# A change to a kernel

A Trainium2 kernel in raw Bass. Each change is traced through the code before it is run; then its result is given, and at the end why.

## The inputs

From the reference program:

~~~python
D_MODEL = 1024
BATCH = 1
SEQ = 1024
DEPTH = 2
HEAD_DIM = 64
N_MIXERS = 4
HEADS_PER_MIXER = D_MODEL // (N_MIXERS * HEAD_DIM)
GROUP_WIDTH = HEADS_PER_MIXER * HEAD_DIM
MIX_WIDTH = N_MIXERS * GROUP_WIDTH
BLOCK = 128
NORM_EPS = 1e-6
MLA_Q_RANK = 192
MLA_KV_RANK = 128
MLA_NOPE = 32
MLA_ROPE = 32
MLA_V = HEAD_DIM
ROPE_BASE = 10000.0
DILATED_PAIRS = ((128, 1), (512, 4), (2048, 16))
DIL_ALIGN = BLOCK * 16
SWA_WINDOW = 128
SWA_KV_HEADS = 2
SWA_GROUP = HEADS_PER_MIXER // SWA_KV_HEADS
N_GROUPS = 4
EXPERTS_PER_GROUP = 8
N_EXPERTS = N_GROUPS * EXPERTS_PER_GROUP
TOP_K = 2
D_EXPERT = 256
EXPERT_BLOCK = 128
IN_SPLITS = (MLA_Q_RANK, MLA_KV_RANK, MLA_ROPE, 3 * GROUP_WIDTH, 3 * GROUP_WIDTH, HEADS_PER_MIXER, GROUP_WIDTH, 2 * SWA_KV_HEADS * HEAD_DIM)
IN_WIDTH = sum(IN_SPLITS)
kernel_name = 'hybrid_headgroup_mla_dilated_fox_swa_hmoe'
_drawn_inputs = setup_inputs
def setup_inputs(seed: int = 0) -> dict:
    key = jax.random.key(seed)
    ks = jax.random.split(key, 20)
    def nrm(k, shape, scale):
        return jax.random.normal(k, shape, jnp.float32) * scale
    def gain(k, shape):
        return 1.0 + 0.02 * jax.random.normal(k, shape, jnp.float32)
    H = HEADS_PER_MIXER
    return {
        'x': nrm(ks[0], (BATCH, SEQ, D_MODEL), 1.0),
        'norm1_g': gain(ks[1], (DEPTH, D_MODEL)),
        'w_in': nrm(ks[2], (DEPTH, D_MODEL, IN_WIDTH), D_MODEL ** -0.5),
        'mla_gcq': gain(ks[3], (DEPTH, MLA_Q_RANK)),
        'mla_gckv': gain(ks[4], (DEPTH, MLA_KV_RANK)),
        'mla_wuq': nrm(ks[5], (DEPTH, MLA_Q_RANK, H * (MLA_NOPE + MLA_ROPE)), MLA_Q_RANK ** -0.5),
        'mla_wukv': nrm(ks[6], (DEPTH, MLA_KV_RANK, H * (MLA_NOPE + MLA_V)), MLA_KV_RANK ** -0.5),
        'qk_gq': gain(ks[7], (DEPTH, N_MIXERS, HEAD_DIM)),
        'qk_gk': gain(ks[8], (DEPTH, N_MIXERS, HEAD_DIM)),
        'fox_bf': 2.0 + 0.5 * jax.random.normal(ks[9], (DEPTH, H), jnp.float32),
        'sink': nrm(ks[10], (DEPTH, H), 0.5),
        'w_o': nrm(ks[11], (DEPTH, MIX_WIDTH, D_MODEL), 0.5 * MIX_WIDTH ** -0.5),
        'norm2_g': gain(ks[12], (DEPTH, D_MODEL)),
        'w_rg': nrm(ks[13], (DEPTH, D_MODEL, N_GROUPS), D_MODEL ** -0.5),
        'b_rg': nrm(ks[14], (DEPTH, N_GROUPS), 0.01),
        'w_re': nrm(ks[15], (DEPTH, D_MODEL, N_EXPERTS), D_MODEL ** -0.5),
        'b_re': nrm(ks[16], (DEPTH, N_EXPERTS), 0.01),
        'w1': nrm(ks[17], (DEPTH, N_EXPERTS, D_MODEL, D_EXPERT), D_MODEL ** -0.5),
        'w3': nrm(ks[18], (DEPTH, N_EXPERTS, D_MODEL, D_EXPERT), D_MODEL ** -0.5),
        'w2': nrm(ks[19], (DEPTH, N_EXPERTS, D_EXPERT, D_MODEL), D_EXPERT ** -0.5),
    }
def setup_inputs(seed=0):
    import zlib
    import numpy as np
    out = dict(_drawn_inputs(seed))
    spreads = {}
    factors = {'norm1_g': 2.763,
     'mla_gcq': 6.918,
     'mla_gckv': 5.742,
     'qk_gq': 3.596,
     'qk_gk': 4.575,
     'sink': 8.0}
    for name, (base, spread) in spreads.items():
        noise = np.random.default_rng([zlib.crc32(name.encode()), seed]).standard_normal(out[name].shape)
        drawn = base * np.exp(spread * noise) if base else spread * noise
        out[name] = jnp.asarray(drawn.astype(out[name].dtype))
    for name, factor in factors.items():
        out[name] = (out[name] * factor).astype(out[name].dtype)
    return out
~~~

## The kernel

This version passes the check below. Parts that the changes do not touch are left out, as marked.

~~~python
import itertools
from contextlib import ExitStack
import concourse.bass as bass
from concourse import mybir
ALU = mybir.AluOpType
ACT = mybir.ActivationFunctionType
AX = mybir.AxisListType
F32 = mybir.dt.float32
I32 = mybir.dt.int32
U32 = mybir.dt.uint32
P = 128
EPS = 1e-6
NEG = -1e30
HD = 64
HEADS = 4
MIXERS = 4
# ... lines 17 to 25 left out
        self.sem, self.per_pass = sem, per_pass
    def at(self, done, k):
        return done * self.per_pass + k
def trunk(nc, ins, consts, scratch, out):
    x_in = ins["x"]
    _, SEQ, D = x_in.shape
    L = ins["w_o"].shape[0]
    NT = SEQ // P
    KT = D // P
# ... lines 35 to 47 left out
    with ctx:
# ... lines 49 to 58 left out
        ident, ones, upto, before = (fixed[:, n * P:(n + 1) * P] for n in range(4))
        iota = fixed[:, 4 * P:5 * P]
        after = itertools.accumulate((5 * P, NT * NROPE, 1, 2 * NT, 1, 1))
# ... lines 62 to 88 left out
        s.NT = NT
# ... lines 90 to 133 left out
        s.before = before
# ... lines 135 to 168 left out
        attend_sems = attend_signals(s)
# ... lines 170 to 176 left out
        s.attend_sems = attend_sems
# ... lines 178 to 180 left out
        for layer in range(L):
            with nc.Block() as block:
                project(nc, s, project_sems, layer, block)
                attend(nc, s, attend_sems, layer, block)
# ... lines 185 to 193 left out
def keep_busy(pe, s, bank, count, cols=512):
# ... lines 195 to 206 left out
def load_w_in(sp, s, g, layer, chunks=range(len(CHUNKS))):
# ... lines 208 to 213 left out
    NT = s.NT
# ... lines 215 to 255 left out
def load_y(sp, s, g, t):
# ... lines 257 to 259 left out
    for a, b, place in ((0, 768, outer), (768, 1024, inner)):
        sp.dma_start(place, rows[:, :, a:b]).then_inc(g.x[t % 2].sem, 16)
def project(nc, s, g, layer, block):
    P_, NT, KT = P, s.NT, s.KT
    D = s.D
    x_t = [s.r_tile[:, j * 1024:(j + 1) * 1024] for j in range(2)]
# ... lines 266 to 284 left out
    def blockfn(block):
        @block.sync
        def _(sp):
            def load_turned(t):
                sp.dma_start(uT_flat[t % 2], ins["x_turned"][t]).then_inc(g.ux[t % 2].sem, 16)
            if layer == 0:
# ... lines 291 to 293 left out
                sp.dma_start(x_t[1], s.x_f[P:2 * P]).then_inc(g.x[1].sem, 16)
# ... lines 295 to 300 left out
            for t in range(NT):
                j = t % 2
                if layer > 0:
                    sp.wait_ge(g.xa.sem, g.xa.at(layer - 1, 4 * (t + 1)))
                    sp.dma_start(s.out_f[t * P:(t + 1) * P], x_t[j]).then_inc(g.xs[j].sem, 16)
                if t + 2 < NT and layer == 0:
                    sp.wait_ge(g.x_sq.sem, g.x_sq.at(0, t + 1))
                    sp.dma_start(x_t[j], s.x_f[(t + 2) * P:(t + 3) * P]).then_inc(g.x[j].sem, 16)
                    sp.wait_ge(g.mm.sem, g.mm.at(0, 6 * (t + 1)))
                    load_turned(t + 2)
                elif t + 2 < NT:
# ... lines 312 to 316 left out
                    sp.dma_start(x_t[j], s.h_dram[(t + 2) * P:(t + 3) * P]).then_inc(g.x[j].sem, 16)
# ... lines 318 to 378 left out
        def _(act):
# ... lines 380 to 391 left out
            def tile(i, j, last):
                t = 2 * i + j
                def evac(c):
# ... lines 395 to 406 left out
                    if c == 4:
                        nc.scalar.activation(s.fg[:, t, :], bk[b][:, 384:388], ACT.Copy,
                                             scale=s.rx[:, j, 2:3]).then_inc(g.mo.sem, 1)
                    nc.scalar.activation(dst, bk[b][:, 0:(384 if c == 4 else CHUNKS[c])], ACT.Copy,
                                         scale=s.rx[:, j, 2:3]).then_inc(g.mo.sem, 1)
# ... lines 412 to 433 left out
                for n in range(3):
                    q = 64 if n == 1 else P
                    nc.scalar.activation(latT[j][0:q, n, :], bk[5][0:q, n * P:(n + 1) * P], ACT.Copy,
                                         scale=s.gain_lat[0:q, n:n + 1]).then_inc(g.lo.sem, 1)
# ... lines 438 to 451 left out
        def _(dve):
            dve.wait_ge(g.small.sem, g.small.at(layer, 16))
            nc.vector.memset(s.junk[:, 2:3], 0.0).then_inc(g.ao.sem, 1)
            def add_rows(i, j):
                t = 2 * i + j
                dve.wait_ge(g.x[j].sem, x_loads(s, layer, i))
                for n, (a, b, place) in enumerate(y_places(s, t)):
                    if n >= 2:
                        dve.wait_ge(g.xa.sem, g.xa.at(layer - 1, 4 * t + n - 1))
                    nc.vector.tensor_tensor(x_t[j][:, a:b], x_t[j][:, a:b], place, ALU.add).then_inc(g.xa.sem, 1)
# ... lines 462 to 545 left out
        def _(pool):
# ... lines 547 to 552 left out
            def scale(t, m):
                n = 8 if m < 3 else 6
                heads = pm[m][:, t, 0:HD * n].rearrange("p (h c) -> p h c", c=HD)
                nc.gpsimd.tensor_tensor(heads, heads, bcast(s.rs[:, t, 8 * m:8 * m + n].unsqueeze(2), [P, n, HD]),
                                        ALU.mult).then_inc(g.sc.sem, 1)
            def rotate(t):
# ... lines 559 to 563 left out
                x1, x2 = hv[:, :, 32:48], hv[:, :, 48:64]
# ... lines 565 to 571 left out
                nc.gpsimd.tensor_tensor(x2, rot[:, 2], rot[:, 3], ALU.add).then_inc(g.rope.sem, 1)
# ... lines 573 to 595 left out
PAIRS = MIXERS * HEADS // 2
MIXER_OF = (1, 0, 2, 3)
# ... lines 598 to 607 left out
        self.bank, self.at = bank, at
# ... lines 609 to 614 left out
        self.items, at = [], 0
# ... lines 616 to 620 left out
        self.both = any(x.nk > 512 for x in self.items)
        self.slot = i % 3
        self.groups = [(g, min(4, at - g)) for g in range(0, at, 4)]
def plan_steps(nt):
    steps = []
    for pair in range(PAIRS):
# ... lines 627 to 630 left out
        for k, b in enumerate(blocks):
            steps.append(Step(len(steps), pair, k, b, k == len(blocks) - 1))
    return steps
def plan_ring(steps):
    ring = [("qk", (0, q), "va"[q % 2]) for q in range(4)]
    for st in steps:
# ... lines 637 to 642 left out
    ring.append(("norm", (PAIRS - 1, 1), "a"))
# ... lines 644 to 653 left out
def heads_at(st):
    if st.pair + 1 == PAIRS:
# ... lines 656 to 659 left out
def attend_signals(s):
    sig = s.counted
    NT = s.NT
    steps = plan_steps(NT)
    ring = plan_ring(steps)
    n = len(steps)
# ... lines 666 to 669 left out
    g.lw = sig("earlier_keys_biased", sum(it.qb > 0 for st in steps if st.m == 2 for it in st.items))
# ... lines 671 to 673 left out
    g.wo = sig("w_o_loaded", 16)
    g.lg = sig("logits_done", n)
    g.mx = sig("logits_biased", sum(len(st.items) for st in steps))
    g.nf = sig("sink_floors", sum(len(st.items) for st in steps if st.window) // 2)
    g.ex = sig("weights_ready", sum(len(st.items) for st in steps))
# ... lines 679 to 684 left out
    g.rd = sig("denominators_inverted", 2 * PAIRS)
    g.dw = sig("denominators_stored", 16 * 2 * PAIRS)
    g.dr = [sig(f"denominators_spread{j}", 32 * PAIRS) for j in range(2)]
    g.cw = sig("gate_sums_stored", 16)
    g.cu = [sig(f"gate_sums_spread{h}", 16) for h in range(HEADS)]
    g.on = sig("heads_out", 2 * PAIRS)
    g.nm = sig("heads_normalised", 2 * PAIRS)
    return g
def attend(nc, s, g, layer, block):
    NT, SEQ = s.NT, s.SEQ
# ... lines 695 to 697 left out
    steps = plan_steps(NT)
    ring = plan_ring(steps)
    ring_at = {(kind, key): n for n, (kind, key, _) in enumerate(ring)}
# ... lines 701 to 706 left out
    def spread_to(n):
        if n >= 2 * PAIRS - 4:
# ... lines 709 to 730 left out
    def last_of(pair):
        return sum(st.pair <= pair for st in steps)
    def items_to(i):
        return sum(len(st.items) for st in steps[:i + 1])
    def step_of(pair, qb):
        return next(st for st in steps if st.pair == pair and qb in st.qbs)
# ... lines 737 to 740 left out
        sem = g.ra if who == "a" else g.rv
# ... lines 742 to 744 left out
    def groups_done(i, who):
        n = ring_at["w", (i, len(steps[i].groups) - 1)]
        return emptied(n, who)
    def spread_denominators(sp, pair, half):
# ... lines 749 to 753 left out
        if n >= 2:
            sp.wait_ge(g.nm.sem, g.nm.at(layer, n - 1))
# ... lines 756 to 758 left out
    def normalise(pool, pair, half):
# ... lines 760 to 763 left out
        nc.gpsimd.tensor_tensor(mine, mine, spread_to(n).rearrange("p (t n) -> p t n", n=P),
                                ALU.mult).then_inc(g.nm.sem, 1)
    s.spread_denominators, s.normalise = spread_denominators, normalise
    @block.sync
    def _(sp):
# ... lines 769 to 776 left out
        for st in steps:
# ... lines 778 to 783 left out
            if st.k == 0 and st.pair == 4:
                sp.wait_ge(g.pv.sem, g.pv.at(layer, last_of(3)))
                sp.dma_start(s.w_o, s.ins["w_o"][layer].rearrange("(k p) n -> p k n", p=P)).then_inc(g.wo.sem, 16)
# ... lines 787 to 798 left out
    def _(pe):
# ... lines 800 to 839 left out
        def logits(st):
# ... lines 841 to 847 left out
            for n, qb in enumerate(st.qbs):
# ... lines 849 to 867 left out
        def values(st):
# ... lines 869 to 873 left out
            for n, qb in enumerate(st.qbs):
# ... lines 875 to 890 left out
        for i in range(AHEAD):
            logits(steps[i])
        for st in steps:
            if st.i + AHEAD < len(steps):
                logits(steps[st.i + AHEAD])
            for n in range(len(st.groups)):
                transpose_weights(st, n)
            if st.i > 0:
                values(steps[st.i - 1])
# ... lines 900 to 907 left out
        values(steps[-1])
        turn_denominators(PAIRS - 1, 1)
    @block.gpsimd
    def _(pool):
# ... lines 912 to 918 left out
        for st in steps:
            for pair, half in norm_at(st):
                if 2 * pair + half < 2 * PAIRS - 2:
# ... lines 922 to 927 left out
    def _(act):
        act.wait_ge(gp.gq.sem, gp.gq.at(layer, 1))
        for q in (1, 3):
            a, half = q // 2, q % 2
            act.wait_ge(g.tp.sem, g.tp.at(layer, q + 1))
            nc.scalar.activation((qT, kT)[a][0][:, 512 * half:512 * half + 512], ring_bank("qk", (0, q)), ACT.Copy,
                                 scale=s.gain_qk[:, MIXERS * a + MIXER_OF[0]:MIXERS * a + MIXER_OF[0] + 1]).then_inc(
                                     g.ra.sem, 1)
        def forget_gates():
# ... lines 937 to 939 left out
            nc.scalar.activation(s.fox[:, 1], s.fox[:, 1], ACT.Exp, scale=-1.0).then_inc(g.fxa.sem, 1)
            act.wait_ge(g.fxa.sem, g.fxa.at(layer, 2))
            nc.scalar.activation(s.fox[:, 2], s.fox[:, 1], ACT.Ln, bias=s.ones[:, 0:1]).then_inc(g.fxa.sem, 1)
        def exponentials(st):
            x = st.pair % 2
            for n, it in enumerate(st.items):
# ... lines 946 to 951 left out
                nc.scalar.activation(p, p, ACT.Exp, bias=top, scale=-1.0,
# ... lines 953 to 985 left out
        for i in range(AHEAD):
            exponentials(steps[i])
        for st in steps:
            for n in range(0, len(st.groups), 2):
                weights_out(st, n)
                if n == 0 and st.i + AHEAD < len(steps):
                    exponentials(steps[st.i + AHEAD])
# ... lines 993 to 999 left out
        heads_done(PAIRS - 1, 1)
    @block.vector
    def _(dve):
# ... lines 1003 to 1009 left out
        def forget_and_max(st):
            x = st.pair % 2
            lower = [it for it in st.items if it.qb > 0]
            for it in lower:
                at, nk = 512 * it.bank, it.nk - P
                nc.vector.tensor_tensor_reduce(
                    out=weights[st.slot][:, it.at * P:it.at * P + nk],
                    in0=s.bank_pairs[it.j][:, at:at + nk], in1=cum_keys[x][it.j][:, 0:nk], scale=1.0, scalar=3e38,
                    op0=ALU.add, op1=ALU.min, accum_out=floor[:, x, it.j, it.qb:it.qb + 1]).then_inc(g.lw.sem, 1)
            if lower:
                done = sum(it.qb > 0 for sp_ in steps[:st.i + 1] if sp_.m == 2 for it in sp_.items)
                dve.wait_ge(g.lw.sem, g.lw.at(layer, done))
            for it in st.items:
                at, nk = 512 * it.bank, it.nk - P
                nc.vector.tensor_tensor_reduce(
                    out=weights[st.slot][:, it.at * P + nk:it.at * P + nk + P],
                    in0=s.bank_pairs[it.j][:, at + nk:at + nk + P], in1=cum_diag[x][it.j][:, nk:nk + P], scale=1.0,
                    scalar=floor[:, x, it.j, it.qb:it.qb + 1] if it.qb > 0 else 3e38,
                    op0=ALU.add, op1=ALU.min, accum_out=negmax[:, x, it.j, it.qb:it.qb + 1]).then_inc(g.mx.sem, 1)
        def bias_and_max(st):
# ... lines 1030 to 1039 left out
            if st.i >= 3:
                last = ring_at["w", (st.i - 3, len(steps[st.i - 3].groups) - 1)]
# ... lines 1042 to 1045 left out
            for n, it in enumerate(st.items):
                at = 512 * it.bank
                nc.vector.tensor_tensor_reduce(
                    out=weights[st.slot][:, it.at * P:(it.at + it.nb) * P],
                    in0=s.bank_pairs[it.j][:, at:at + it.nk], in1=tab(st, it), scale=1.0, scalar=3e38,
# ... lines 1051 to 1101 left out
        for i in range(AHEAD):
            bias_and_max(steps[i])
        for st in steps:
# ... lines 1105 to 1107 left out
            if st.i + AHEAD < len(steps):
                bias_and_max(steps[st.i + AHEAD])
# ... lines 1110 to 1117 left out
        invert(PAIRS - 1, 1)
# ... lines 1119 to 1130 left out
SETS = 7
# ... lines 1132 to 1136 left out
def plan_units(experts_n):
# ... lines 1138 to 1154 left out
    left_by = {r: max(n for n, u in enumerate(units) if r in u.ranks) for r in needed}
    place = {r: (c, 0) for c, r in enumerate(needed[:SETS])}
    first_loads, todo = [(c, r) for c, r in enumerate(needed[:SETS])], needed[SETS:]
    for n, u in enumerate(units):
        u.sets, u.loads = [place[r] for r in u.ranks], []
        for r in u.ranks:
            if left_by[r] == n and todo:
                c, use = place[r]
                place[todo[0]] = (c, use + 1)
# ... lines 1164 to 1167 left out
def route_signals(s):
    sig = s.counted
    NT, E = s.NT, s.E
# ... lines 1171 to 1174 left out
    g.wo = sig("output_projected", NT - 2 * SQUARES)
    g.tc = sig("weights_combined", 4)
    g.sc = sig("rows_combined", 4 * SQUARES)
    g.pp = sig("pair_products", 7 * SQUARES)
    g.fc = sig("first_products_copied", SQUARES)
    g.su = sig("pair_sums", SUMS * SQUARES)
# ... lines 1181 to 1191 left out
    g.pl = sig("place_steps", PLACE_STEPS * NT)
    g.tb = sig("slots_summed", NT)
    g.gd = sig("gate_differences", 2 * NT)
    g.ge = sig("gate_exps", 2 * NT)
# ... lines 1196 to 1240 left out
def weight_sets(s, last_layer):
    n13, n2 = s.KT * 2 * s.F, s.F // P * s.D
    n = n13 + n2
    at = s.KT * s.coff[-1] + s.KT * CHUNKS[-1] - 2 * n
# ... lines 1245 to 1248 left out
    tiles = whole(s.r_tile[:, s.NT * s.D - n:s.NT * s.D])
# ... lines 1250 to 1252 left out
    return [middle, low, split, after_w_o, beside, *((top, tiles) if last_layer else (tiles, top))]
def tiles_at_sets(s, last_layer):
    return range(s.NT if last_layer else s.F // P)
CHOICE_STEPS, PLACE_STEPS, GATE_STEPS, RANK_STEPS = 14, 6, 6, 8
SQUARES, SUMS = 3, 9
def route_experts(nc, s, g, layer):
    NT, KT, D, R, NG, E, F = s.NT, s.KT, s.D, s.R, s.NG, s.E, s.F
# ... lines 1260 to 1266 left out
    x_t = pair_of(8192, D)
    hT = [a.rearrange("p (k n) -> p k n", k=KT) for a in pair_of(10240, D)]
    squares = w[:, 21248:21248 + D]
    at = [12288]
# ... lines 1271 to 1279 left out
    both, upto_now = [take(E) for _ in range(2)], [take(E) for _ in range(2)]
# ... lines 1281 to 1298 left out
    h_t = [s.r_tile[:, t * D:(t + 1) * D] for t in range(NT)]
    mix = [a.rearrange("p (k n) -> p k n", k=KT) for a in h_t]
    half, wide = KT // 2, D // 2
    b11, b12, b21, b22 = (s.w_o[:, half * a:half * (a + 1), wide * b:wide * (b + 1)] for a in range(2) for b in range(2))
    at_top = s.KT * s.coff[-1] + s.KT * CHUNKS[-1] - 3 * half * wide
    combined = [s.r_win[:, at_top + half * wide * n:at_top + half * wide * (n + 1)] for n in range(3)]
    combined.append(s.extra[:, 0:half * wide])
    t1, t2, t3, n4 = (a.rearrange("p (k n) -> p k n", k=half) for a in combined)
# ... lines 1307 to 1313 stand in the diff
    xg = pair_of(8192, D)
    xT = hT
    sil, hid = pair_of(21248, F), pair_of(21248 + 2 * F, F)
# ... lines 1317 to 1329 left out
    def load_x(eng, t):
        src = s.x_f if layer == 0 else s.out_f
        if layer > 0:
            xs = s.project_sems.xs[t % 2]
            eng.wait_ge(xs.sem, xs.at(layer - 1, 16 * (t // 2 + 1)))
        eng.dma_start(x_t[t % 2], rows(src, t)).then_inc(g.x[t % 2].sem, 16)
    with nc.Block() as block:
        @block.sync
        def _(sp):
            load_x(sp, 0)
            load_x(sp, 1)
# ... lines 1341 to 1344 left out
            s.spread_denominators(sp, PAIRS - 1, 1)
            if layer == 0:
                sp.reg_mov(s.reloads, 0)
            with passes(sp):
# ... lines 1349 to 1351 left out
                def load_w13(c, e):
                    for n, name in enumerate(("w1", "w3")):
# ... lines 1354 to 1358 left out
                for c, e in first_loads[:AT_ONCE]:
                    if c == AFTER_W_O:
                        sp.wait_ge(g.h.sem, g.h.at(layer, NT))
                    if c == SPLIT:
                        sp.wait_ge(g.pp.sem, g.pp.at(layer, 7 * SQUARES))
# ... lines 1364 to 1369 left out
                for n, (c, e) in enumerate(ranked):
# ... lines 1371 to 1377 left out
                for n in range(U):
# ... lines 1379 to 1388 left out
                    if n == U - 2:
                        sp.wait_ge(g.ym.sem, g.ym.at(done, n))
                        for t in tiles_at_sets(s, last_layer):
                            sp.dma_start(h_t[t], rows(s.h_dram, t)).then_inc(g.hb.sem, 16)
# ... lines 1393 to 1402 left out
            if last_layer:
# ... lines 1404 to 1406 left out
                for t in range(NT):
                    sp.wait_ge(g.ad.sem, 2 * (t + 1))
                    sp.dma_start(rows(s.out_f, t), h_t[t]).then_inc(g.st.sem, 16)
                sp.wait_ge(g.st.sem, 16 * NT)
        @block.gpsimd
        def _(pool):
            def combine(p, first, last):
# ... lines 1414 to 1416 left out
                for n in range(first, last):
                    to, a, b, op, read_by = sums[n]
                    if p > 0:
# ... lines 1420 to 1426 stand in the diff
            combine(0, 0, 1)
            s.normalise(pool, PAIRS - 1, 0)
            combine(0, 1, 4)
            s.normalise(pool, PAIRS - 1, 1)
            for p in range(1, SQUARES):
# ... lines 1432 to 1463 left out
                next_round(pool)
        @block.tensor
# ... lines 1466 to 1475 stand in the diff
                if part == 7:
                    mm.then_inc(g.wo.sem, 1)
            def pair_part(p, part):
                n, k0 = part // 2, 2 * (part % 2)
                a11, a12, a21, a22 = quarters(p)
                rows, weights, bank = ((a11, b11, 0), (a12, b21, 1), (s3, t3, 2), (s2, t2, 3), (a22, n4, 1), (s1, t1, 2),
# ... lines 1482 to 1493 stand in the diff
                    if n in combined_rows:
                        pe.wait_ge(g.sc.sem, g.sc.at(layer, 4 * p + combined_rows[n]))
                    if n in combined_weights:
                        pe.wait_ge(g.tc.sem, g.tc.at(layer, combined_weights[n]))
                rows = rows.rearrange("p (k n) -> p k n", k=half)
                for k in range(k0, k0 + 2):
                    mm = pe.matmul(bk[bank][:, :], rows[:, k, :], weights[:, k, :], start=(k == 0),
                                   stop=(k == half - 1))
                if k0 == 2:
                    mm.then_inc(g.pp.sem, 1)
            def transpose_h(t):
                pe.wait_ge(g.h.sem, g.h.at(layer, t + 1))
                if t > 0:
                    pe.wait_ge(g.xo.sem, g.xo.at(layer, 2 * t))
                    pe.wait_ge(g.lc.sem, g.lc.at(layer, t))
                xs = h_t[t].rearrange("p (q k) -> p k q", k=KT)
                for k in range(KT):
                    mm = pe.transpose(bk[4 + k // 4][:, (k % 4) * P:(k % 4 + 1) * P], xs[:, k, :], s.ident[:, :])
                mm.then_inc(g.hT.sem, 1)
            def router_logits(t):
                pe.wait_ge(g.xo.sem, g.xo.at(layer, 2 * t + 2))
                if t == 0:
                    pe.wait_ge(g.wr.sem, g.wr.at(layer, 32))
                for k in range(KT):
                    part = HD * (k % 2)
                    mm = pe.matmul(bk[5][part:part + R, 0:P], w_r[:, k, :], hT[t % 2][:, k, :], start=(k < 2),
                                   stop=(k >= KT - 2))
# ... lines 1521 to 1526 stand in the diff
                j = t % 2
                pe.wait_ge(g.ch.sem, g.ch.at(layer, CHOICE_STEPS * (t + 1) - 1))
                if t > 0:
                    pe.wait_ge(g.pl.sem, g.pl.at(layer, PLACE_STEPS * t))
                pe.matmul(bk[6][:, 64:64 + E], s.before[:, :], both[j], start=True, stop=False)
                pe.matmul(bk[6][:, 64:64 + E], s.ones[:, :], upto_now[1 - j], start=False, stop=True).then_inc(
                    g.ps.sem, 1)
            def sum_slots(t):
                j, last = t % 2, t == NT - 1
                pe.wait_ge(g.pl.sem, g.pl.at(layer, PLACE_STEPS * (t + 1)))
                if not last:
                    pe.wait_ge(g.gv.sem, g.gv.at(layer, GATE_STEPS * (t + 1)))
                for k in range(2):
                    mm = pe.matmul(bk[7][:, 0:P], code[j][:, k, :], place1[j][:, k, :],
                                   start=False, stop=(last and k == 1))
                mm.then_inc(g.tb.sem, 1)
# ... lines 1543 to 1565 left out
                rank_slots(bk[6], 0, slice(2 * E, P), 0)
                return rank_slots(bk[6], 1, slice(2 * E, P), 1)
            pe.matmul(bk[7][:, 0:P], s.ident[:, :], bcast(s.junk[:, 0:1], [P, P]), start=True, stop=False)
# ... lines 1569 to 1619 stand in the diff
            project_part(t + 1, 6)
            sum_slots(t - 1)
            project_part(t + 1, 7)
            count_pairs(t)
# ... lines 1624 to 1626 left out
            router_logits(t + 1)
            turn_logits(t + 1)
            sum_slots(t)
            keep_busy(pe, s, bk[1], 2)
            count_pairs(t + 1)
# ... lines 1632 to 1638 left out
            sum_slots(NT - 1)
# ... lines 1640 to 1719 left out
        def _(act):
            if not last_layer:
                load_tables(act, s, s.project_sems, layer + 1)
# ... lines 1723 to 1731 stand in the diff
                nc.scalar.activation(s.rx[:, t % 2, 1:2], s.rx[:, t % 2, 0:1], ACT.Sqrt,
                                     bias=s.eps[:, 0:1]).then_inc(g.rt.sem, 1)
            def gate_exps(t):
                j = t % 2
                act.wait_ge(g.gd.sem, g.gd.at(layer, 2 * t + 2))
                nc.scalar.activation(eg[j], dg[j], ACT.Exp, accum_out=sums[j][:, 0:1]).then_inc(g.ge.sem, 1)
                nc.scalar.activation(sums[j][:, 1:2], sums[j][:, 3:4], ACT.Exp).then_inc(g.ge.sem, 1)
            def copy_turned(t):
                act.wait_ge(g.lt.sem, g.lt.at(layer, t + 1))
                if t >= 2:
                    act.wait_ge(g.lm.sem, g.lm.at(layer, t - 1))
                nc.scalar.activation(turned[t % 2][0:HD + R, :], bk[5][0:HD + R, 0:P], ACT.Copy).then_inc(g.lc.sem, 1)
            def copy_product(p):
                act.wait_ge(g.pp.sem, g.pp.at(layer, 7 * p + 1))
# ... lines 1746 to 1756 stand in the diff
                done = count(act)
                def first_half(n):
                    j, col = n % 2, units[n].col
# ... lines 1760 to 1762 left out
                    nc.scalar.activation(y_t[j][:, 0:512], bk[6][:, :], ACT.Copy,
                                         scale=slot_gates[:, col:col + 1]).then_inc(g.ya.sem, 1)
                act.wait_ge(g.sg.sem, g.sg.at(done, 1) + layer)
                for n in range(U):
                    j, col = n % 2, E + units[n].col
                    act.wait_ge(g.hm.sem, g.hm.at(done, n + 1))
                    nc.scalar.activation(sil[j], bk[2 + j][:, 0:F], ACT.Silu,
                                         scale=slot_gates[:, col:col + 1]).then_inc(g.sl.sem, 1)
# ... lines 1771 to 1776 left out
                next_round(act)
        @block.vector
        def _(dve):
# ... lines 1780 to 1792 stand in the diff
                    (x11, x11, u2, 1, 0), (h11, x11, bk[1], 2, 1), (x2, x2, twice(bk[2]), 3, 0),
                    (u2, u2, bk[3], 4, 0), (x12, x12, u2, 4, 4), (x2, x2, twice(u2), 4, 4),
# ... lines 1795 to 1803 stand in the diff
                    dve.wait_ge(g.sc.sem, g.sc.at(layer, 4 * p + 3))
                if earlier:
                    dve.wait_ge(g.su.sem, g.su.at(layer, SUMS * p + earlier))
                done = v.tensor_tensor(to, a, b, ALU.add)
                if n <= SUMS:
                    done.then_inc(g.su.sem, 1)
                else:
                    done.then_inc(g.h.sem, 2)
            def evac_hT(t):
                dve.wait_ge(g.hT.sem, g.hT.at(layer, t + 1))
                if t == 1:
                    normal = s.attend_sems.nm
                    dve.wait_ge(normal.sem, normal.at(layer, 2 * PAIRS))
                for half in range(2):
                    v.tensor_tensor(
# ... lines 1819 to 1824 stand in the diff
                j = t % 2
                n = [0]
                def step(ins):
                    n[0] += 1
                    ins.then_inc(g.ch.sem, 1)
                def link(ins):
                    step(ins)
                    dve.wait_ge(g.ch.sem, g.ch.at(layer, CHOICE_STEPS * t + n[0]))
                dve.wait_ge(g.r.sem, g.r.at(layer, t + 1))
                dve.wait_ge(g.lm.sem, g.lm.at(layer, t + 1))
                step(v.scalar_tensor_tensor(out=gl[:, t, 0:NG], in0=bk[6][:, 0:NG], scalar=rr[:, t, 0:1],
                                            in1=s.route_b[:, 0:NG], op0=ALU.mult, op1=ALU.add))
                link(v.scalar_tensor_tensor(out=lg[j], in0=bk[6][:, NG:R], scalar=rr[:, t, 0:1],
                                            in1=s.route_b[:, NG:R], op0=ALU.mult, op1=ALU.add))
                link(v.max(gm[:, t, :], gl[:, t, :]))
                link(v.max_index(gi[j], gm[:, t, :], gl[:, t, :]))
                link(v.tensor_copy(gif[j], gi[j][:, 0:1]))
                link(v.tensor_scalar(other[j], s.iota[:, 0:NG], gif[j], -1.0, ALU.is_equal, ALU.add))
                link(v.scalar_tensor_tensor(out=masked[j].rearrange("p (g e) -> p g e", g=NG),
                                            in0=bcast(other[j].unsqueeze(2), [P, NG, s.PER]), scalar=BIG,
                                            in1=lg[j].rearrange("p (g e) -> p g e", g=NG),
                                            op0=ALU.mult, op1=ALU.add))
                link(v.max(em[:, t, :], masked[j]))
                link(v.max_index(ei[j], em[:, t, :], masked[j]))
                link(v.tensor_copy(eif[:, t, :], ei[j][:, 0:2]))
                step(v.tensor_scalar(masks[j][:, 0, :], s.iota[:, 0:E], eif[:, t, 0:1], None, ALU.is_equal))
                link(v.tensor_scalar(masks[j][:, 1, :], s.iota[:, 0:E], eif[:, t, 1:2], None, ALU.is_equal))
                link(v.tensor_tensor(both[j], masks[j][:, 0, :], masks[j][:, 1, :], ALU.add))
                step(v.tensor_tensor(upto_now[j], upto_now[1 - j], both[j], ALU.add))
                assert n[0] == CHOICE_STEPS, n[0]
                step2 = v.tensor_tensor(dg[j], gl[:, t, 0:NG], bcast(gm[:, t, 0:1], [P, NG]), ALU.subtract)
                step2.then_inc(g.gd.sem, 1)
                v.tensor_tensor(sums[j][:, 3:4], em[:, t, 1:2], em[:, t, 0:1], ALU.subtract).then_inc(g.gd.sem, 1)
            def place(t):
                j = t % 2
                n = [0]
                def step(ins):
                    n[0] += 1
                    ins.then_inc(g.pl.sem, 1)
                def link(ins):
                    step(ins)
                    dve.wait_ge(g.pl.sem, g.pl.at(layer, PLACE_STEPS * t + n[0]))
                if t >= 2:
                    dve.wait_ge(g.tb.sem, g.tb.at(layer, t - 1))
                for k in range(2):
                    step(v.tensor_scalar(code[j][:, k, 0:E], masks[j][:, k, :], s.targets[:, 2 * t + k:2 * t + k + 1],
                                         None, ALU.mult))
                if t == NT - 1:
                    v.memset(code[j][:, :, 2 * E:P], 0.0)
                dve.wait_ge(g.ps.sem, g.ps.at(layer, t + 1))
                link(v.tensor_tensor(prod[j], masks[j], bcast(bk[6][:, 64:64 + E].unsqueeze(1), [P, 2, E]), ALU.mult))
                link(v.tensor_reduce(rel[:, t, :], prod[j], AX.X, ALU.add))
                step(v.tensor_scalar(place1[j][:, 0, :], s.iota, rel[:, t, 0:1], None, ALU.is_equal))
                step(v.tensor_scalar(place1[j][:, 1, :], s.iota, rel[:, t, 1:2], None, ALU.is_equal))
                assert n[0] == PLACE_STEPS, n[0]
            def weigh(t):
                j = t % 2
                n = [0]
                def step(ins):
                    n[0] += 1
                    ins.then_inc(g.gv.sem, 1)
                def link(ins):
                    step(ins)
                    dve.wait_ge(g.gv.sem, g.gv.at(layer, GATE_STEPS * t + n[0]))
                dve.wait_ge(g.ge.sem, g.ge.at(layer, 2 * t + 2))
                link(v.scalar_tensor_tensor(out=sums[j][:, 2:3], in0=sums[j][:, 1:2], scalar=1.0,
                                            in1=sums[j][:, 0:1], op0=ALU.add, op1=ALU.mult))
                link(v.reciprocal(gates[:, t, 0:1], sums[j][:, 2:3]))
                link(v.tensor_tensor(gates[:, t, 1:2], gates[:, t, 0:1], sums[j][:, 1:2], ALU.mult))
                for k in range(2):
                    step(v.tensor_scalar(code[j][:, k, 2 * E:3 * E], masks[j][:, k, :], gates[:, t, k:k + 1], None,
                                         ALU.mult))
                step(v.tensor_scalar(code[j][:, :, 3 * E:4 * E], masks[j], rr[:, t, 0:1], None, ALU.mult))
                assert n[0] == GATE_STEPS, n[0]
# ... lines 1899 to 1945 left out
            dve.wait_ge(s.attend_sems.wo.sem, s.attend_sems.wo.at(layer, 16))
            for n, (to, a, b) in enumerate(((t1, b12, b11), (t3, b22, b12), (t2, b22, t1), (n4, b21, t2))):
# ... lines 1948 to 1990 stand in the diff
            dve.wait_ge(g.tb.sem, g.tb.at(layer, NT))
            v.tensor_copy(slots_t[:, :], bk[7][:, 0:P]).then_inc(g.t0.sem, 1)
            dve.wait_ge(g.p0.sem, g.p0.at(layer, 1))
# ... lines 1994 to 2005 left out
            weigh(NT - 1)
# ... lines 2007 to 2013 left out
            with passes(dve):
# ... lines 2015 to 2042 left out
                def next_codes(part):
                    n = 2 * NT
                    def wide(a, cols):
# ... lines 2046 to 2049 left out
                    if part == 0:
                        v.tensor_tensor(here, along(E), wide(flat[1], E), ALU.is_equal).then_inc(g.nv.sem, 1)
                        v.memset(next_code[:, :, E:2 * E], 0.0).then_inc(g.nv.sem, 1)
                        v.tensor_tensor(next_place, along(P), wide(flat[0], P), ALU.is_equal).then_inc(g.nv.sem, 1)
                    else:
                        dve.wait_ge(g.nv.sem, g.nv.at(done, 3))
                        for c in (2, 3):
                            v.tensor_tensor(next_code[:, :, E * c:E * (c + 1)], here, wide(flat[c], E),
                                            ALU.mult).then_inc(g.nv.sem, 1)
                        dve.wait_ge(g.nv.sem, g.nv.at(done, 5))
                        v.tensor_tensor(here, here, wide(s.targets, E), ALU.mult).then_inc(g.nv.sem, 1)
# ... lines 2061 to 2085 left out
            if last_layer:
                for t in range(NT):
                    dve.wait_ge(g.yg[t].sem, 32)
                    for k in range(2):
                        v.tensor_tensor(h_t[t], h_t[t], yg[t][k], ALU.add).then_inc(g.ad.sem, 1)
# ... lines 2091 to 2107 left out
    mult = sum(((dist >= 0) & (dist <= w) & (dist % dl == 0)).astype(np.float64)
               for w, dl in ((128, 1), (512, 4), (2048, 16)))
# ... lines 2110 to 2149 left out
def kernel(**inputs):
# ... lines 2151 to 2164 left out
    scratch = {
        "h": nc.dram_tensor("residual", (seq, d), F32, kind="Internal").ap(),
        "den": nc.dram_tensor("denominators", (depth, 2 * PAIRS, 2, seq // P // 2, P), F32, kind="Internal").ap(),
# ... lines 2168 to 2173 left out
~~~

## The check

Each version is built for the chip and then run in the instruction-level simulator with its race detector on. The run must end, and the outputs must be finite and agree with the reference within bounds. A version can fail by a data race, a semaphore race, a deadlock, NaN or inf, wrong values, a read of memory that it has not written, or a refusal by the build. The simulator fills memory that was never written with NaN and refuses most reads of bytes that still belong to an earlier tile. The race detector takes semaphore waits and drains, with what follows from them, as order. Queue order serves between TensorE's matmuls and transposes, except in the row-tile case below; on another engine it does not order a compute instruction's write after an earlier compute instruction's read, whatever the distance. It also counts as data races, when nothing orders them, two engines on one PSUM bank and 32-partition quadrant, reads included; two matmuls from different row tiles of one tiling mode into one bank and quadrant; and two Pool instructions in which different Q7 cores both read or both write the same 16 partitions, the cores being counted from each operand's start partition. A wait on an engine's compute instruction covers its earlier compute instructions. Most reads of SBUF or PSUM bytes last written under another tensor's name are refused, padding included.

## Change 1, to the kernel above

~~~diff
--- before.py
+++ after.py
@@ -1307,7 +1307,7 @@
     s1, s2, s3, s4 = (s.extra[:, half * (wide + P * n):half * (wide + P * (n + 1))] for n in range(4))
     u2 = s.r_win[:, 0:wide]
     def quarters(p):
-        return [h_t[2 * p + a][:, wide * b:wide * (b + 1)] for a in range(2) for b in range(2)]
+        return [h_t[2 * p + 1 + a][:, wide * b:wide * (b + 1)] for a in range(2) for b in range(2)]
     w13 = [a.rearrange("p (c k n) -> p c k n", c=2, k=KT) for a, _ in weight_sets(s, last_layer)]
     w2 = [a.rearrange("p (k n) -> p k n", k=F // P) for _, a in weight_sets(s, last_layer)]
     y_t = pair_of(6144, D)
@@ -1420,7 +1420,7 @@
                         pool.wait_ge(g.pp.sem, g.pp.at(layer, 7 * (p - 1) + read_by))
                     if n > 0:
                         pool.wait_ge(s.attend_sems.nm.sem, s.attend_sems.nm.at(
-                            layer, 2 * PAIRS - 1 + 2 * p // (NT // 2)))
+                            layer, 2 * PAIRS - 1 + (2 * p + 2) // (NT // 2)))
                     if n > 1:
                         pool.wait_ge(g.sc.sem, g.sc.at(layer, 4 * p + n))
                     nc.gpsimd.tensor_tensor(to, a, b, op).then_inc(g.sc.sem, 1)
@@ -1466,10 +1466,13 @@
         def _(pe):
             def project_part(t, part):
                 c, k0 = part // 4, 2 * (part % 4)
-                if t == 2 * SQUARES and part == 0:
+                if t == 0 and part == 3:
+                    normal = s.attend_sems.nm
+                    pe.wait_ge(normal.sem, normal.at(layer, 2 * PAIRS - 1))
+                if t > 0 and part == 0:
                     pe.wait_ge(g.su.sem, g.su.at(layer, SUMS * SQUARES))
-                if t == 2 * SQUARES + 1 and part == 4:
-                    pe.wait_ge(g.h.sem, g.h.at(layer, t - 1))
+                if t > 0 and part == 4:
+                    pe.wait_ge(g.h.sem, g.h.at(layer, t))
                 for k in range(k0, k0 + 2):
                     mm = pe.matmul(bk[2 * (t % 2) + c][:, :], mix[t][:, k, :], s.w_o[:, k, 512 * c:512 * c + 512],
                                    start=(k == 0), stop=(k == KT - 1))
@@ -1482,12 +1485,12 @@
                                        (s4, b22, 3))[n]
                 if n == 1 and k0 == 2:
                     normal = s.attend_sems.nm
-                    pe.wait_ge(normal.sem, normal.at(layer, 2 * PAIRS - 1 + 2 * p // (NT // 2)))
+                    pe.wait_ge(normal.sem, normal.at(layer, 2 * PAIRS - 1 + (2 * p + 2) // (NT // 2)))
                 if k0 == 0:
                     read_by = (SUMS * (p - 1) + 4, SUMS * (p - 1) + 7, SUMS * p, 0, SUMS * p + 2, SUMS * p + 3,
                                SUMS * p + 4)[n]
-                    if n == 3 and p > 0:
-                        pe.wait_ge(g.h.sem, g.h.at(layer, 2 * p))
+                    if n == 3 and p > 0 or n == 0 and p == 0:
+                        pe.wait_ge(g.h.sem, g.h.at(layer, 2 * p + 1))
                     elif read_by > 0:
                         pe.wait_ge(g.su.sem, g.su.at(layer, read_by))
                     combined_rows, combined_weights = {2: 1, 3: 3, 5: 2, 6: 4}, {2: 2, 3: 3, 4: 4, 5: 1}
@@ -1521,6 +1524,8 @@
                 mm.then_inc(g.lt.sem, 1)
             def turn_logits(t):
                 pe.wait_ge(g.lc.sem, g.lc.at(layer, t + 1))
+                if t > 0:
+                    pe.wait_ge(g.pl.sem, g.pl.at(layer, PLACE_STEPS * (t - 1) + 1))
                 pe.matmul(bk[6][:, 0:R], turned[t % 2][0:HD + R, :], both_parts[0:HD + R, :], start=True,
                           stop=True).then_inc(g.lm.sem, 1)
             def count_pairs(t):
@@ -1569,51 +1574,40 @@
             pe.wait_ge(g.bp.sem, g.bp.at(layer, 1))
             s_wo = s.attend_sems.wo
             pe.wait_ge(s_wo.sem, s_wo.at(layer, 16))
-            for part in range(14):
-                pair_part(0, part)
-            for p in range(1, SQUARES):
+            for part in range(8):
+                project_part(0, part)
+            for p in range(SQUARES):
                 def more(*parts):
                     for part in parts:
                         pair_part(p, part)
-                for n, t in enumerate((2 * p - 2, 2 * p - 1)):
-                    at = 7 * n
-                    more(at)
+                tiles = (0,) if p == 0 else (2 * p - 1, 2 * p)
+                more(0, 1)
+                for n, t in enumerate(tiles):
+                    if n == 1:
+                        more(7)
                     transpose_h(t)
-                    more(at + 1, at + 2)
+                    more(*((2, 3) if n == 0 else (8, 9)))
                     router_logits(t)
-                    more(at + 3)
+                    more(4 + 6 * n)
                     turn_logits(t)
-                    more(at + 4)
+                    more(5 + 6 * n)
                     if t > 0:
                         sum_slots(t - 1)
-                    more(at + 5)
+                    more(6 + 6 * n)
                     count_pairs(t)
-                    more(at + 6)
+                more(*(range(7, 14) if p == 0 else (13,)))
             t = 2 * SQUARES
-            project_part(t, 0)
-            transpose_h(t - 2)
-            project_part(t, 1)
-            project_part(t, 2)
-            router_logits(t - 2)
-            project_part(t, 3)
-            turn_logits(t - 2)
-            project_part(t, 4)
-            sum_slots(t - 3)
-            project_part(t, 5)
-            count_pairs(t - 2)
+            project_part(t + 1, 0)
             transpose_h(t - 1)
-            project_part(t, 6)
-            project_part(t, 7)
+            project_part(t + 1, 1)
             router_logits(t - 1)
-            project_part(t + 1, 0)
+            project_part(t + 1, 2)
             turn_logits(t - 1)
-            project_part(t + 1, 1)
-            sum_slots(t - 2)
-            project_part(t + 1, 2)
-            count_pairs(t - 1)
             transpose_h(t)
             project_part(t + 1, 3)
+            sum_slots(t - 2)
             project_part(t + 1, 4)
+            count_pairs(t - 1)
             router_logits(t)
             project_part(t + 1, 5)
             turn_logits(t)
@@ -1723,9 +1717,9 @@
             def scale(t):
                 act.wait_ge(g.h.sem, g.h.at(layer, t + 1))
                 act.dma_start(rows(s.h_dram, t), h_t[t]).then_inc(g.hs.sem, 16)
-                if t < 2 * SQUARES and t % 2 == 0:
-                    load_x(act, t + 2)
-                    load_x(act, t + 3)
+                for n in ((2,) if t == 0 else (t + 2, t + 3) if t % 2 else ()):
+                    if n < NT:
+                        load_x(act, n)
                 nc.scalar.activation(squares, h_t[t], ACT.Square, scale=D ** -0.5,
                                      accum_out=s.rx[:, t % 2, 0:1]).then_inc(g.sq.sem, 1)
                 act.wait_ge(g.sq.sem, g.sq.at(layer, t + 1))
@@ -1746,11 +1740,21 @@
                 if p > 0:
                     act.wait_ge(g.su.sem, g.su.at(layer, SUMS * (p - 1) + 6))
                 nc.scalar.activation(u2, bk[0][:, :], ACT.Copy).then_inc(g.fc.sem, 1)
+            scale(0)
             copy_product(0)
-            for t in range(NT):
+            copy_turned(0)
+            gate_exps(0)
+            for p in range(1, SQUARES + 1):
+                scale(2 * p - 1)
+                if p < SQUARES:
+                    copy_product(p)
+                copy_turned(2 * p - 1)
+                scale(2 * p)
+                gate_exps(2 * p - 1)
+                copy_turned(2 * p)
+                gate_exps(2 * p)
+            for t in range(2 * SQUARES + 1, NT):
                 scale(t)
-                if t % 2 == 0 and 0 < t // 2 + 1 < SQUARES:
-                    copy_product(t // 2 + 1)
                 copy_turned(t)
                 gate_exps(t)
             with passes(act):
@@ -1780,13 +1784,13 @@
             v = nc.vector
             def h_tile(t):
                 j = t % 2
-                dve.wait_ge(g.wo.sem, g.wo.at(layer, t - 2 * SQUARES + 1))
+                dve.wait_ge(g.wo.sem, g.wo.at(layer, 1 if t == 0 else 2))
                 dve.wait_ge(g.x[j].sem, g.x[j].at(layer, 16 * (t // 2 + 1)))
                 v.tensor_tensor(h_t[t], pairs[j][:, :], x_t[j], ALU.add).then_inc(g.h.sem, 1)
             def pair_sum(p, n):
                 h11, h12, h21, h22 = quarters(p)
-                x11, x12, x21, x22 = (x_t[a][:, wide * b:wide * (b + 1)] for a in range(2) for b in range(2))
-                x2 = x_t[1].rearrange("p (c n) -> p c n", c=2)
+                x11, x12, x21, x22 = (x_t[1 - a][:, wide * b:wide * (b + 1)] for a in range(2) for b in range(2))
+                x2 = x_t[0].rearrange("p (c n) -> p c n", c=2)
                 def twice(a):
                     return bcast(a.unsqueeze(1), [P, 2, wide])
                 to, a, b, product, earlier = (
@@ -1795,9 +1799,10 @@
                     (h21, x21, bk[1], 5, 6), (h22, x22, bk[2], 6, 6), (x12, x12, bk[2], 6, 5),
                     (h12, x12, bk[3], 7, 9))[n - 1]
                 dve.wait_ge(g.pp.sem, g.pp.at(layer, 7 * p + product))
-                if n in (1, 3):
-                    j = n // 2
-                    dve.wait_ge(g.x[j].sem, g.x[j].at(layer, 16 * (p + 1)))
+                if n == 1:
+                    dve.wait_ge(g.x[1].sem, g.x[1].at(layer, 16 * (p + 1)))
+                if n == 3:
+                    dve.wait_ge(g.x[0].sem, g.x[0].at(layer, 16 * (p + 2)))
                 if n == 1:
                     dve.wait_ge(g.fc.sem, g.fc.at(layer, p + 1))
                 if n == 2:
@@ -1819,6 +1824,7 @@
                         hT[t % 2][:, 4 * half:4 * half + 4, :], bk[4 + half].rearrange("p (k n) -> p k n", k=4),
                         bcast(s.gain2[:, 4 * half:4 * half + 4].unsqueeze(2), [P, 4, P]),
                         ALU.mult).then_inc(g.xo.sem, 1)
+            def root_hT(t):
                 dve.wait_ge(g.rt.sem, g.rt.at(layer, t + 1))
                 v.reciprocal(rr[:, t, :], bcast(s.rx[:, t % 2, 1:2], [P, 2])).then_inc(g.r.sem, 1)
             def choose(t):
@@ -1948,43 +1954,45 @@
                 if n >= 2:
                     dve.wait_ge(g.tc.sem, g.tc.at(layer, 2 * n - 3))
                 v.tensor_tensor(to, a, b, ALU.subtract).then_inc(g.tc.sem, 1)
-            for n in range(1, SUMS + 2):
-                pair_sum(0, n)
-            for p in range(1, SQUARES):
-                t = 2 * p - 2
+            h_tile(0)
+            for p in range(SQUARES):
+                def add_products(*steps):
+                    for n in steps:
+                        pair_sum(p, n)
+                t = max(0, 2 * p - 1)
                 evac_hT(t)
-                pair_sum(p, 1)
+                root_hT(t)
+                add_products(1, 2)
                 choose(t)
-                pair_sum(p, 2)
-                pair_sum(p, 3)
+                add_products(3)
                 place(t)
                 weigh(t)
-                for n in (4, 5, 6):
-                    pair_sum(p, n)
-                evac_hT(t + 1)
-                pair_sum(p, 7)
-                choose(t + 1)
-                pair_sum(p, 8)
-                pair_sum(p, 9)
-                place(t + 1)
-                weigh(t + 1)
-                pair_sum(p, 10)
+                if p == 0:
+                    add_products(4, 5, 6, 7, 8, 9, 10)
+                else:
+                    add_products(4)
+                    evac_hT(t + 1)
+                    root_hT(t + 1)
+                    add_products(5, 6, 7)
+                    choose(t + 1)
+                    add_products(8, 9)
+                    place(t + 1)
+                    add_products(10)
+                    weigh(t + 1)
             t = 2 * SQUARES
-            evac_hT(t - 2)
-            choose(t - 2)
-            place(t - 2)
-            weigh(t - 2)
             evac_hT(t - 1)
-            h_tile(t)
+            root_hT(t - 1)
             choose(t - 1)
+            evac_hT(t)
             place(t - 1)
             weigh(t - 1)
-            evac_hT(t)
+            root_hT(t)
             choose(t)
             h_tile(t + 1)
             place(t)
             evac_hT(t + 1)
             weigh(t)
+            root_hT(t + 1)
             choose(t + 1)
             place(t + 1)
             rank_experts()
~~~

### Trace

1. Hunks in order (NT=8, KT=8, SQUARES=3, SUMS=9, PAIRS=8).
- `quarters(p)` now covers tiles 2p+1, 2p+2 of `h_t`.
- Pool `combine`: the `nm` wait uses (2p+2)//4.
- `project_part`: new `nm` wait for t=0; `su` and `h` waits for t>0; banks `bk[2*(t%2)+c]`.
- `pair_part`: `nm` index; `h` wait at 2p+1, also for n=0, p=0.
- `turn_logits`: new `pl` wait; bank 6.
- PE order: tile 0 projected first, three pairs, then tile 7.
- ACT `scale`: new `load_x` schedule; ACT order.
- `h_tile`: `wo` count. `pair_sum`: `x_t` halves swapped, `g.x` waits.
- `root_hT` split out of `evac_hT` (`rt`, `r`, `rr`, `s.rx`).
- DVE order.

2. Counts per layer. `wo` is declared 8-6=2; tiles 0 and 7 each increment once, and `h_tile` waits 1 and 2. `h` gains 1 (tile 0), 2+2+2 (step 10), 1 (tile 7), total 8. After pair p it reads 2p+3, so tiles up to 2p+2 are complete, which matches `h.at(layer, t + 1)`. `pair_part` parts: p=0 runs 0,1,2,3,4,5,6,7..13; p>0 runs 0,1,2,3,4,5,6,7,8,9,10,11,12,13. All 14 appear, in order.

3. `nm` waits. Pairs hold tiles (1,2), (3,4), (5,6): (2p+2)//4 = 0, 1, 1, giving 15, 16, 16. Tile 4 is in the second half, and pair 1 now asks for 16. Tile 0 part 3 reads chunks 6, 7 after 15. Pool reaches `normalise(.., 0)` after `combine(0, 0, 1)`, whose printed waits are all skipped for p=0, n=0. Which chunks each sum reads is left out.

4. x loads. Sync loads tiles 0, 1; `scale(0)` loads 2; `scale(1)` 3, 4; `scale(3)` 5, 6; `scale(5)` 7; `scale(7)` none. Tile 2 overwrites `x_t[0]` after h≥1, when `h_tile(0)` has read it. `scale(1)` waits h≥2, met only by step 10 of pair 0, which covers the earlier DVE steps on both buffers. `x[1]` counts tiles 1,3,5,7: pair p needs 16(p+1), tile 7 needs 64. `x[0]` counts 0,2,4,6: pair p needs 16(p+2). Each slot has one DMA in flight, since each load follows the reader of the previous one.

5. Banks 0 to 3. Tile 0 writes banks 0, 1 and `h_tile(0)` reads `pairs[0]`. Product 0 of pair 0 waits h≥1 before writing bank 0; product 1 writes bank 1 later on the same queue, behind that wait. Product 3 of pair p>0 writes bank 3 after h≥2p+1, the step 10 that read it. Tile 7 writes bank 2 after su≥27 (step 9 of pair 2) and bank 3 at part 4 after h≥7 (step 10). Both close.

6. Deadlock, p=0. PE: parts 0,1, `transpose_h(0)` (h≥1). ACT: `scale(0)` needs h≥1, `copy_product(0)` pp≥1, `copy_turned(0)` lt≥1. DVE: `evac_hT(0)`, `root_hT(0)`, step 1 (pp≥1, fc≥1), step 2 (pp≥2: part 3, before `router_logits(0)`), `choose(0)` (lm≥1). PE part 4 needs su≥0, then `turn_logits(0)`. Step 3 needs pp≥3 (part 5), `place(0)` needs `count_pairs(0)` after part 6. Part 8 needs su≥2, part 10 su≥3, part 12 su≥4, and step 4 needs pp≥4 (part 7). No cycle.

7. Deadlock, p=1 (tiles 1, 2). `scale(1)` needs h≥2, `copy_product(1)` pp≥8 (part 1) and su≥6. Part 4 needs su≥9, part 6 h≥3: both from pair 0. `turn_logits(1)` needs pl≥1 from `place(0)`. `transpose_h(2)` follows part 7 and needs lc≥2; step 4 needs part 7, then `evac_hT(2)`. Part 8 needs su≥11, part 10 su≥12, part 12 su≥13: steps 2, 3, 4 precede. Steps 5, 6 need parts 9, 11; part 11 follows `turn_logits(2)`, needing `copy_turned(2)`, behind `gate_exps(1)`, which needs `choose(1)`, already done. Step 10 needs part 13, after `count_pairs(2)`, which needs `choose(2)`, earlier on DVE. `place(t)` needs tb≥t-1: `place(2)` needs `sum_slots(0)`, issued in tile 1. p=2 repeats this with tiles 3, 4; `scale(2p)` needs h≥2p+1, available.

8. Deadlock, tail. PE: part 0, `transpose_h(5)`, `router_logits(5)`, `turn_logits(5)` (pl≥25, inside `place(4)`), `transpose_h(6)` (xo≥12, lc≥6), `sum_slots(4)` (gv≥30), `count_pairs(5)`. DVE: `evac_hT(5)`, `root_hT(5)`, `choose(5)`, `evac_hT(6)`, `place(5)` (tb≥4, ps≥6). `count_pairs(5)` needs only `choose(5)` and `place(4)`. `root_hT(6)` needs `scale(6)`, behind `copy_turned(5)`. `h_tile(7)` needs part 7, behind `turn_logits(6)` and `sum_slots(5)`, whose needs precede it on DVE. No cycle in the printed lines; lines 1624 to 1626 are left out.

9. `s.rx[:, t % 2, 1:2]`: does the Sqrt of `scale(t)` follow the reciprocal of tile t-2? `scale(2)` now runs before `gate_exps(1)` but after `gate_exps(0)`, whose gd≥2 comes from `choose(0)`, later on DVE than `root_hT(0)`. `scale(4)` follows `gate_exps(2)`, `scale(6)` follows `gate_exps(4)`, odd tiles follow `gate_exps(t-1)`. Ordered.

10. `squares` and rx column 0: each Square follows the `sq` wait of the previous `scale`. Column 0 of slot j was read by the Sqrt of t-2; the `sq` wait in `scale(t-1)` is on a later ACT instruction and covers it.

11. `eg`, `sums[j]`: `gate_exps(t)` waits on `choose(t)`, after `weigh(t-2)` on DVE. On DVE itself, `choose(t)` writes `masks[j]` after `weigh(t-2)` read them; `choose(t-1)` lies between with its `link` waits, including t=6, where `weigh(4)` precedes `choose(5)`. `code[j]` in `place(t)` waits tb≥t-1, and `weigh(t)` follows it.

12. Bank 6: PE writes columns 0:36 in `turn_logits(t)`; DVE reads 0:36 in `choose(t-1)` and 64:96 in `place(t-1)`. Is the write ordered after `place(t-1)`'s read? The new wait is pl≥6(t-1)+1. `place(t-1)` produces counts 6(t-1)+1 to 6t: two `code` steps, then the bank 6 read as count 6(t-1)+3. The new wait therefore covers only the first `code` step, not the read. Other paths: `turn_logits(t)` waits lc, from lt, from `router_logits(t)`, which waits xo≥2t+2 from `evac_hT(t)`. If `evac_hT(t)` follows `place(t-1)` on DVE, that covers it. This holds for t=1 to 5, and t=7 (`place(6)` precedes `evac_hT(7)`).

13. For t=6 the DVE order is `choose(5)`, `evac_hT(6)`, `place(5)`, so xo≥14 does not cover it. PE between `count_pairs(5)` and `turn_logits(6)`: `router_logits(6)` (xo≥14), `project_part(7, 5)` (no wait), then lc≥7 and pl≥31. `copy_turned(6)` on ACT follows `scale(6)` (h≥7), `gate_exps(5)` (gd≥12, `choose(5)`), lt≥7, lm≥5. None is later than pl count 31. `sum_slots(5)`, which waits pl≥36, comes after `turn_logits(6)`. So the matmul into `bk[6][:, 0:R]` and DVE's read of `bk[6][:, 64:64 + E]` (count 33, after ps≥6) are unordered, on all 128 partitions of one bank. The Trainium skill, "PSUM — Partial Sum Buffer", states that two engines on one bank and quadrant collide even at disjoint columns. In the old order `evac_hT(6)` came after `place(5)`.

14. `transpose_h(6)` writes banks 4, 5 after xo≥12 and lc≥6, which cover both readers; `router_logits(6)` waits xo≥14. `count_pairs(5)` waits ch≥83, past `choose(5)`'s bank 6 reads, and pl≥30.

15. Counts, loads, banks 0 to 5 and the wait graph close. The missing order in step 13 holds on every schedule, since no wait of `turn_logits(6)` reaches pl count 33. The detector should report a bank 6 conflict between TensorE and VectorE in layer 0.

Verdict before the run: it fails with a data race (chance of passing: 7 in 100).

### Result

The version failed with a data race.

~~~text
PsumBankConflict: PSUM bank conflict (core 0): PE WRITE(banks3) and the earlier DVE READ(banks3) both use PSUM bank 6, partitions 0-31, and nothing orders them: the earlier instruction is DVE instruction #757 and engine PE is only synchronized with DVE instructions through #755.
Prior Instruction I-8288 : DVE TensorTensor wait:S[pairs_counted]>=6 out=[dt.float32@r_proj_set+13258:[[22528, 128], [1, 64]]] in=[dt.float32@r_proj_set+13002:[[22528, 128], [1, 64]], dt.float32@banks3_set+64:[[1024, 128], [0, 2], [1, 32]]] op=AluOpType.mult  update:S[place_steps]++1
Current Instruction I-5961 :  PE Matmult wait:S[place_steps]>=31 out=[dt.float32@banks3_set:[[1024, 128], [1, 36]]] in=[dt.float32@r_proj_set+14769:[[22528, 100], [1, 36]], dt.float32@r_proj_set+22272:[[22528, 100], [1, 128]]] start_tensor_calc=True stop_tensor_calc=True tile_size=(128, 128) tile_position=(0, 0)  update:S[router_logits_done]++1
~~~

## Trying a fix

Step 13 found it: DVE #757, the `prod` multiply reading `banks3_set+64`, increments `place_steps` to 33, while PE's `turn_logits(6)` waits for 31, reaching #755. The wait must count that read; `+ 3` in `turn_logits` supplies this for every tile and keeps the interleaving.

~~~diff
--- before.py
+++ after.py
@@ -1526,5 +1526,5 @@
                 pe.wait_ge(g.lc.sem, g.lc.at(layer, t + 1))
                 if t > 0:
-                    pe.wait_ge(g.pl.sem, g.pl.at(layer, PLACE_STEPS * (t - 1) + 1))
+                    pe.wait_ge(g.pl.sem, g.pl.at(layer, PLACE_STEPS * (t - 1) + 3))
                 pe.matmul(bk[6][:, 0:R], turned[t % 2][0:HD + R, :], both_parts[0:HD + R, :], start=True,
                           stop=True).then_inc(g.lm.sem, 1)
~~~

The third increment of `place(t - 1)` belongs to its bank 6 read, so the matmul now follows that read. The read waits for `count_pairs(t - 1)`, which PE issues before `turn_logits(t)`; `place(5)` also needs tb≥4, met by `sum_slots(3)`, so no cycle arises. No count or space changes. The risk left is a second fault, hidden so far by this one, in reordered lines that rest on left-out code. Chance of passing: 84 in 100.

The patched version passed the check.

The run confirms that a wait counting the bank 6 read closes the fault and exposes no second one; the patched version was not run on a chip. The patch cures the fault. It gives up only the freedom of `turn_logits(6)` to run beside that read or before it, since other tiles already had the order. Putting `evac_hT(6)` back behind `place(5)` would also mend it, at the cost of part of the change.

## Why change 1 failed

The deciding rule is in the message and in the Trainium skill, "PSUM — Partial Sum Buffer", which agree: two engines on one bank and quadrant need ordering, even at disjoint columns. Before the change, `evac_hT(t)` followed `place(t - 1)` on DVE, so the `g.xo` wait in `router_logits(t)` covered the read. On a chip an overlap in time raises `PSUM_COLLISION`, and the colliding reader mostly gets wrong data; whether these two overlap there is not run.

The trace in hindsight. Steps 12 and 13 decided it, and their counts hold. One clause of step 7 is false: "Steps 5, 6 need parts 9, 11". In `pair_sum`, steps 5 and 6 wait for product 4 (part 7), step 7 for product 5 (part 9), and steps 8 and 9 for product 6 (part 11); the absence of a cycle still follows. Steps 3 and 8 rested partly on left-out lines (the `sums` table, the end of the PE order), and step 5 assumed `pairs[0]` is banks 0, 1. The patched version keeps those lines and passed, so in the simulator none of them hid a further fault.

To carry over. When a stage is moved earlier in an engine's queue, list the accesses, PSUM reads included, that a wait on it used to cover, and see that each is still ordered where it has to be. For a replacement wait on a multi-step counter, count the increments up to the last instruction that must be covered; in PSUM that includes each one on the same bank and quadrant, whatever its columns.
